# Hybrid gated linear attention and retention block with mixture-of-experts layer

A Trainium2 kernel in Tile, and a series of changes to it. Each change is traced through the code, then its result is given.

The kernel normalises the input, runs gated linear attention and retention over two halves of 512 tokens, projects the result, and routes each token to two of 32 experts. In `Acc`, TensorE multiplies operands that are split into a high and a low F32R part with three products each, accumulating in PSUM tiles that share one tag, `bank`, with eight slots. For each expert up to 112 rows are gathered from `u2_d` into one of three `xgs` buffers, passed through gate, up and down products, and, except for the last expert, added into `h_d` by an indirect DMA; `overflow()` handles rows beyond that capacity inside a runtime conditional. At the end the rows of `h_d` are normalised into `out`, while the last expert's rows are finished on chip in `hr` and scattered over them. Tile derives all waits from the accesses in program order and grants the slots of each tag.

## The inputs

The reference program's inputs, by name, type and shape:

~~~text
x: float32 [1, 1024, 1024]
positions: int32 [1, 1024]
norm_mix_w: float32 [1, 1024]
w_in: float32 [1, 1024, 11280]
gla_gk_up: float32 [1, 16, 512]
gla_gk_bias: float32 [1, 512]
gla_norm_w: float32 [1, 256]
w_branch_gla: float32 [1, 1024, 1024]
ret_norm_w: float32 [1, 2048]
w_branch_ret: float32 [1, 2048, 1024]
w_out: float32 [1, 1024, 1024]
norm_ffn_w: float32 [1, 1024]
router_group_w: float32 [1, 1024, 4]
router_group_b: float32 [1, 4]
router_expert_w: float32 [1, 4, 1024, 8]
router_expert_b: float32 [1, 4, 8]
expert_w_gate: float32 [1, 32, 1024, 512]
expert_w_up: float32 [1, 32, 1024, 512]
expert_w_down: float32 [1, 32, 512, 1024]
norm_final_w: float32 [1024]
~~~

## The kernel

This version passes the check below. Parts that the changes do not touch are left out, as marked.

~~~python
import numpy as np
import concourse.bass as bass
import concourse.tile as tile
from concourse import mybir
from concourse.bass import ds
import concourse._compat as _compat
def _warn_once_fixed(msg, *args, **kwargs):
    kwargs.pop("level", None)
_compat.warn_once_per_call_stack = _warn_once_fixed
_compat.log.warn_once_per_call_stack = _warn_once_fixed
bass.log.warn_once_per_call_stack = _warn_once_fixed
F32 = mybir.dt.float32
F32R = mybir.dt.float32r
BF16 = mybir.dt.bfloat16
I32 = mybir.dt.int32
AF = mybir.ActivationFunctionType
OP = mybir.AluOpType
AX = mybir.AxisListType
EPS = 1e-6
D = 1024
SEQ = 1024
HALF = 512
NEXP = 32
OFF_GQ, OFF_GK, OFF_GV, OFF_GG, OFF_GD = 0, 512, 1024, 2048, 3072
OFF_RQ, OFF_RK, OFF_RV, OFF_RG = 3088, 4112, 5136, 7184
OFF_MA, OFF_MB = 9232, 10256
GUARD = -60.0
BIG = 3.0e38
NSLOT = 36
NRAW = 5
CAP = 112
_COLS = {}
_W = 0
# ... lines 34 to 37 left out
CONST_W = _W
def _const_table():
    t = np.zeros((128, CONST_W), np.float32)
    def put(name, a):
        o, w = _COLS[name]
        t[:, o:o + w] = np.asarray(a, np.float64).reshape(128, w).astype(np.float32)
# ... lines 44 to 61 left out
TWO_PI = (6.283203125, -1.7818063497543335e-05, 2.430840251310684e-10)
PI = float(np.float32(np.pi))
STEPS = []
def STEP(tc, name):
    STEPS.append((tc.nc.next_id(), name))
def hybrid_block(tc, a, out, dbg=None):
    nc = tc.nc
    ACT, DVE, PE, POOL, SP = nc.scalar, nc.vector, nc.tensor, nc.gpsimd, nc.sync
# ... lines 70 to 88 left out
    consts = top.enter_context(tc.tile_pool(name="consts", bufs=1))
    psum = top.enter_context(tc.tile_pool(name="psum", bufs=8, space=bass.MemoryType.PSUM))
    wraw = top.enter_context(tc.tile_pool(name="wraw", bufs=2))
    wsp = top.enter_context(tc.tile_pool(name="wsp", bufs=2))
    small = top.enter_context(tc.tile_pool(name="small", bufs=2))
    def bank(shape=(128, 512), dt=F32):
        return psum.tile(list(shape), dt, name="bank", tag="bank")
    def rsqrt(dst, src, n, p=128):
        t = small.tile([128, 16], I32, name="rs_i", tag="rs_i")[:p, :n]
        y = small.tile([128, 16], F32, name="rs_y", tag="rs_y")[:p, :n]
        b = small.tile([128, 16], F32, name="rs_b", tag="rs_b")[:p, :n]
# ... lines 100 to 105 left out
    def split(hi, lo, src, scale=None):
        if scale is None:
            ACT.copy(hi, src)
            DVE.tensor_sub(lo, src, hi.bitcast(F32))
        else:
            ACT.activation(hi, src, AF.Copy, scale=scale)
            DVE.scalar_tensor_tensor(lo, src, scale, hi.bitcast(F32), op0=OP.mult, op1=OP.subtract)
    class Acc:
        def __init__(self, ps, n):
            self.ps, self.n, self.i = ps, n, 0
        def add(self, lh, ll, rh, rl):
            for l, r in ((lh, rh), (lh, rl), (ll, rh)):
                PE.matmul(self.ps, l, r, start=self.i == 0, stop=self.i == 3 * self.n - 1)
                self.i += 1
    def load_w(src, kt, n, swap=False):
        raw = wraw.tile([128, kt, n], F32, name="w_raw", tag="w_raw")
        SP.dma_start(raw, src)
        if swap:
            hi = wsp.tile([128, kt, 2, n // 2], F32R, name="w_hi", tag="w_hi")
            lo = wsp.tile([128, kt, 2, n // 2], F32R, name="w_lo", tag="w_lo")
# ... lines 126 to 129 left out
        else:
            hi = wsp.tile([128, kt, n], F32R, name="w_hi", tag="w_hi")
            lo = wsp.tile([128, kt, n], F32R, name="w_lo", tag="w_lo")
# ... lines 133 to 136 left out
    ypool = top.enter_context(tc.tile_pool(name="ypool", bufs=8))
    rsm = top.enter_context(tc.tile_pool(name="rsm", bufs=1))
    upool = top.enter_context(tc.tile_pool(name="upool", bufs=4))
    mixers = contextlib.ExitStack()
    trig = mixers.enter_context(tc.tile_pool(name="trig", bufs=1))
    slots = mixers.enter_context(tc.tile_pool(name="slots", bufs=NSLOT))
    def slot(shape=(128, 512), dt=F32):
        return slots.tile(list(shape), dt, name="slot", tag="slot")
# ... lines 145 to 147 left out
    ct = consts.tile([128, CONST_W], F32, name="ct")
    SP.dma_start(ct, a["consts"])
    def C(name):
        o, w = _COLS[name]
        return ct[:, o:o + w]
# ... lines 153 to 158 left out
    def column(eng, name, src, n):
        t = consts.tile([128, n], F32, name=name)
        eng.dma_start(t, src.rearrange("(n p) -> p n", p=128))
        return t
    nmix = column(SP, "nmix", a["norm_mix_w"][0], 8)
    gkb = column(POOL, "gkb", a["gla_gk_bias"][0], 4)
    gku = consts.tile([16, 512], F32, name="gku")
# ... lines 166 to 169 left out
    wr = consts.tile([128, 8, 36], F32, name="wr")
# ... lines 171 to 173 left out
    rb = consts.tile([128, 36], F32, name="rb")
# ... lines 175 to 178 left out
    strict_b = consts.tile([128, 128], BF16, name="strict_b")
    DVE.tensor_copy(strict_b, C("strict"))
    ones_b = consts.tile([128, 128], BF16, name="ones_b")
    DVE.memset(ones_b, 1.0)
    s_gla = consts.tile([128, 4, 256], F32, name="s_gla")
    E_all = consts.tile([128, 2, 8, 32], F32, name="E_all")
    rk_all = consts.tile([128, 8, 2], F32, name="rk_all")
    rows_v = consts.tile([128, 8, 2, 2], F32, name="rows_v")
    DVE.tensor_copy(rows_v[:, :, :, 0], desth)
    DVE.tensor_copy(rows_v[:, :, :, 1], destl)
    wts_v = consts.tile([128, 8, 2, 3], BF16, name="wts_v")
    rows_b = consts.tile([128, 8, 2, 2, 32], BF16, name="rows_b")
    wts_b = consts.tile([128, 8, 2, 3, 32], BF16, name="wts_b")
    avs = consts.tile([128, 8, 2, CAP], BF16, name="avs")
    base = consts.tile([128, 32], F32, name="base")
    DVE.memset(base, 0.0)
    flag_i = consts.tile([1, 2], I32, name="flag_i")
# ... lines 196 to 198 left out
    def sq_sum(dst, src, cols):
        j = small.tile([128, 512], BF16, name="junk", tag="junk")[:src.shape[0], :cols]
        ACT.activation(j, src, AF.Square, accum_out=dst)
    def rms_tail(rstd, s2, n, p=128):
        ss = small.tile([128, 16], F32, name="ss")
        DVE.tensor_add(ss[:p, :n], s2[:p, :n, 0], s2[:p, :n, 1])
        DVE.tensor_scalar(ss[:p, :n], ss[:p, :n], 1.0 / D, EPS, op0=OP.mult, op1=OP.add)
        rsqrt(rstd[:p, :n], ss[:p, :n], n, p)
    class Half:
        def __init__(self, half):
            self.half, self.tok0 = half, HALF * half
            self.kept = {}
            self.x = x_t[:, 4 * half:4 * half + 4, :]
        def load_x(self):
            if self.half == 0:
                self.xn = x0
                return
            self.xn = [[slot(), slot()] for t in range(4)]
            for t in range(4):
                for c in range(2):
                    SP.dma_start(self.xn[t][c], self.x[:, t, 512 * c:512 * c + 512])
        def norm_x(self, t):
            s2 = small.tile([128, 4, 2], F32, name="s2")
            rstd = small.tile([128, 16], F32, name="rstd")
            for c in range(2):
                sq_sum(s2[:, 0, c:c + 1], self.xn[t][c], 512)
            rms_tail(rstd, s2, 1)
            for c in range(2):
                DVE.tensor_scalar(self.xn[t][c], self.xn[t][c], rstd[:, 0:1], None, op0=OP.mult)
        def turn_tile(self, ps, k, t):
            PE.transpose(ps[:, 128 * t:128 * t + 128], self.xn[t][k // 4][:, 128 * (k % 4):128 * (k % 4) + 128], ident)
        def turn_out(self, ps, k):
            if k % 4 == 0:
                self.ut = [upool.tile([128, 4, HALF], F32R, name=n, tag="big") for n in ("uh", "ul")]
            hi, lo = (z[:, k % 4, :] for z in self.ut)
            split(hi, lo, ps, nmix[:, k:k + 1])
            self.uh.append(hi)
            self.ul.append(lo)
        def start_x(self):
            self.uh, self.ul = [], []
            banks = [bank() for k in range(8)]
            for t in range(4):
                self.norm_x(t)
                for k in range(8):
                    self.turn_tile(banks[k], k, t)
            for k in range(8):
                self.turn_out(banks[k], k)
        def turn_x(self):
            self.uh, self.ul = [], []
            for k in range(8):
                ps = bank()
                for t in range(4):
                    self.turn_tile(ps, k, t)
                self.turn_out(ps, k)
        def feat(self, w, c0):
            ps = bank()
            acc = Acc(ps, 8)
            for k in range(8):
                acc.add(w[0][:, k, c0:c0 + 128], w[1][:, k, c0:c0 + 128], self.uh[k], self.ul[k])
            return ps
        def toks(self, w, part, accs):
            if part == 0:
                accs[:] = [Acc(bank(), 8) for t in range(4)]
            for t in range(4):
                for k in range(4):
                    s = slice(128 * t, 128 * t + 128)
                    accs[t].add(self.uh[4 * part + k][:, s], self.ul[4 * part + k][:, s], w[0][:, k, :], w[1][:, k, :])
        def gate(self, w, i, c, keep=False):
            for j in range(2):
                ps = self.feat(w, 128 * j)
                s = slot()
                ACT.activation(s, ps, AF.Sigmoid)
                if keep:
                    self.kept[2 * c + j] = s
                else:
                    SP.dma_start(sm_d[i][:, 2 * c + j, :], s)
        def decay_in(self, w):
            ps = self.feat(w, 0)
            self.gd = slot((16, 512))
            ACT.copy(self.gd, ps[0:16, :])
# ... lines 279 to 290 left out
        def decay_b(self):
            self.mn = small.tile([128, 4], F32, name="mn")
            for h in range(4):
                e, l = self.es[h], self.la[h]
                ACT.activation(e, e, AF.Ln, bias=1.0)
                DVE.tensor_sub(l, l, e)
                SP.dma_start(la_d[:, h, :], l)
                DVE.tensor_tensor_scan(e, C("reset"), l, 0.0, op0=OP.mult, op1=OP.add)
                DVE.tensor_reduce(self.mn[:, h:h + 1], e.rearrange("p (c i) -> p c i", c=4)[:, :, 127], axis=AX.X, op=OP.min)
        def decay_c(self):
            self.ep, self.en = [], []
            self.el = small.tile([128, 4, 4], F32, name="el")
# ... lines 303 to 310 left out
            mn1 = small.tile([128, 1], F32, name="mn1")
            DVE.tensor_reduce(mn1, self.mn, axis=AX.X, op=OP.min)
            self.mn1 = mn1
        def decay_d(self):
            ps = bank()
            PE.transpose(ps[0:1, 0:128], self.mn1, ident)
            mn2 = small.tile([1, 2], F32, name="mn2")
            DVE.tensor_reduce(mn2[:, 0:1], ps[0:1, 0:128], axis=AX.X, op=OP.min)
            DVE.tensor_scalar(mn2[:, 1:2], mn2[:, 0:1], 16.0 * GUARD, None, op0=OP.is_lt)
            DVE.tensor_copy(flag_i[:, self.half:self.half + 1], mn2[:, 1:2])
        def gla_q(self, w, pair):
            self.qt = []
            for j in range(2):
                ps = self.feat(w, 128 * j)
                q = self.ep[2 * pair + j]
                DVE.scalar_tensor_tensor(q, ps, 128.0 ** -0.5, q, op0=OP.mult, op1=OP.mult)
                self.qt.append(q)
        def gla_k(self, w, pair):
            self.kt = []
            for j in range(2):
                ps = self.feat(w, 128 * j)
                k = self.en[2 * pair + j]
                DVE.tensor_mul(k, ps, k)
                self.kt.append(k)
# ... lines 335 to 354 left out
        def gla_scores(self):
            self.sc, self.kk = [], []
            for j in range(2):
                q, k = self.qt[j], self.kt[j]
                ps = bank((128, 4, 128))
                for c in range(4):
                    PE.matmul(ps[:, c, :], k[:, 128 * c:128 * c + 128], q[:, 128 * c:128 * c + 128], start=True, stop=True)
                sc = slot((128, 4, 128))
                DVE.tensor_mul(sc, ps, mask[:, None, :].broadcast_to([128, 4, 128]))
# ... lines 364 to 370 left out
        def gla_chunk(self, c, pair):
            half = self.half
            first = half == 0 and c == 0
            last = half == 1 and c == 3
            self.og = getattr(self, "og", {})
            po = bank((128, 2, 256))
            so = slot((128, 2, 256))
            self.og[pair, c] = so
            for j in range(2):
                h = 2 * pair + j
                vc = self.v[c][:, j, :]
                PE.matmul(po[:, j, :], self.sc[j][:, c, :], vc, start=True, stop=first)
                if not first:
                    PE.matmul(po[:, j, :], self.qt[j][:, 128 * c:128 * c + 128], s_gla[:, h, :], start=False, stop=True)
                if not last:
                    pu = bank((128, 256))
                    PE.matmul(pu, self.kk[j][:, c, :], vc, start=True, stop=True)
                    el = self.el[:, h, c:c + 1]
                    if first:
                        DVE.tensor_scalar(s_gla[:, h, :], pu, el, None, op0=OP.mult)
                    else:
                        tmp = small.tile([128, 256], F32, name="s_tmp", tag="s_tmp")
                        DVE.tensor_add(tmp, pu, s_gla[:, h, :])
                        DVE.tensor_scalar(s_gla[:, h, :], tmp, el, None, op0=OP.mult)
            ACT.copy(so, po)
        def gla_exact(self):
            half = self.half
            flag = nc.values_load(flag_i[0:1, half:half + 1], min_val=0, max_val=1)
            with tc.If(flag > 0):
                ones = small.tile([128, 1], F32, name="ones_f")
                DVE.memset(ones, 1.0)
                def room(dt=F32):
                    return ypool.tile([128, HALF], dt, name="yb", tag="yb")
                def feats(c0):
                    ps = bank()
                    for k in range(8):
                        w, u = room(), room()
                        SP.dma_start(w[:, :128], w_in[:, k, c0:c0 + 128])
                        DVE.tensor_add(u, self.uh[k].bitcast(F32), self.ul[k].bitcast(F32))
                        PE.matmul(ps, w[:, :128], u, start=k == 0, stop=k == 7)
                    return ps
                for h in range(4):
                    q, k, al = room(), room(), room()
# ... lines 414 to 422 left out
                    with tc.For_i(0, 256, n) as i:
                        s0 = small.tile([128, n], F32, name="s0")
# ... lines 425 to 428 left out
                        s1 = small.tile([128, n], F32, name="s1")
                        ps = bank((128, 4, n))
                        for u in range(n):
                            vb, kv = room(), room()
                            SP.dma_start(vb, vt_d[ds(i + (256 * h + u), 1), :].broadcast_to([128, HALF]))
                            DVE.tensor_mul(kv, k, vb)
                            DVE.tensor_tensor_scan(vb, al, kv, s0[:, u:u + 1], op0=OP.mult, op1=OP.add)
                            DVE.tensor_copy(s1[:, u:u + 1], vb[:, HALF - 1:HALF])
                            DVE.tensor_mul(kv, vb, q)
                            for t in range(4):
                                PE.matmul(ps[:, t, u:u + 1], kv[:, 128 * t:128 * t + 128], ones, start=True, stop=True)
                        ob = small.tile([128, 4, n], F32, name="ob")
                        ACT.copy(ob, ps)
# ... lines 442 to 448 left out
        def gla_norm(self, pair):
            ss = small.tile([128, 16], F32, name="ss")[:, :8]
            rstd = small.tile([128, 16], F32, name="rstd")[:, :8]
            for t in range(4):
                for j in range(2):
                    sq_sum(ss[:, 2 * t + j:2 * t + j + 1], self.og[pair, t][:, j, :], 256)
            DVE.tensor_scalar(ss, ss, 1.0 / 256, EPS, op0=OP.mult, op1=OP.add)
            rsqrt(rstd, ss, 8)
            for t in range(4):
                for j in range(2):
                    o = self.og[pair, t][:, j, :]
                    DVE.scalar_tensor_tensor(o, o, rstd[:, 2 * t + j:2 * t + j + 1], self.gg[pair, t][:, j, :],
                                             op0=OP.mult, op1=OP.mult)
        def gla_turn(self, pair):
            if pair == 0:
# ... lines 464 to 483 left out
        def angles(self):
# ... lines 485 to 488 left out
            DVE.tensor_copy(n_, pos_i)
            DVE.tensor_scalar(ang, n_, C("theta"), None, op0=OP.mult)
            MG = 1.5 * 2.0 ** 23
            DVE.tensor_scalar(n_, ang, 1.0 / (2.0 * np.pi), MG, op0=OP.mult, op1=OP.add)
            DVE.tensor_scalar(n_, n_, MG, None, op0=OP.subtract)
            DVE.tensor_scalar(nh, n_, MG * 2048, None, op0=OP.add)
            DVE.tensor_scalar(nh, nh, MG * 2048, None, op0=OP.subtract)
            DVE.tensor_sub(nl, n_, nh)
            for i, c in enumerate(TWO_PI[:2]):
                DVE.scalar_tensor_tensor(r, nh, -c, ang if i == 0 else r, op0=OP.mult, op1=OP.add)
                DVE.scalar_tensor_tensor(r, nl, -c, r, op0=OP.mult, op1=OP.add)
            DVE.scalar_tensor_tensor(r, n_, -TWO_PI[2], r, op0=OP.mult, op1=OP.add)
            self.sin = trig.tile([128, HALF], F32, name="sin_t")
            self.cos = trig.tile([128, HALF], F32, name="cos_t")
            def wrap(z, tmp):
                DVE.tensor_scalar(tmp, z, PI, -2.0 * np.pi, op0=OP.is_gt, op1=OP.mult)
                DVE.tensor_add(z, z, tmp)
            wrap(r, ang)
            DVE.tensor_scalar(ang, r, -PI, 2.0 * np.pi, op0=OP.is_lt, op1=OP.mult)
            DVE.tensor_add(r, r, ang)
            DVE.tensor_scalar(r, r, PI, -PI, op0=OP.min, op1=OP.max)
# ... lines 510 to 514 left out
        def rotary(self, w):
            pe, po = self.feat(w, 0), self.feat(w, 128)
            res = []
            for p0, p1, op in ((pe, po, OP.subtract), (po, pe, OP.add)):
# ... lines 519 to 524 left out
                res.append((t0, hi, lo))
            return res
        def ret_k(self, w):
            self.kr = self.rotary(w)
        def ret_q(self, w):
            self.qr = self.rotary(w)
# ... lines 531 to 542 left out
        def ret_scores(self):
            self.ph, self.pl = [], []
            for j in range(4):
# ... lines 546 to 548 left out
                acc = Acc(ps[:, :512 - i0], 2)
                s = slice(128 * j, 128 * j + 128)
                for two in range(2):
                    _, khi, klo = self.kr[two]
# ... lines 553 to 556 left out
                dg = small.tile([128, 128], F32, name="diag", tag="diag")
# ... lines 558 to 563 left out
        def ret_v(self, w, part, h):
            if part == 0:
                self.accs = []
            self.toks(w, part, self.accs)
            if part == 1:
                self.vh = [slot(dt=F32R) for _ in range(4)]
                self.vl = [slot(dt=F32R) for _ in range(4)]
                for t in range(4):
                    split(self.vh[t], self.vl[t], self.accs[t].ps, gneg[:, h, t:t + 1])
        def ret_g(self, w, part, h):
            if part == 0:
                self.accs = []
            self.toks(w, part, self.accs)
            if part == 1:
                self.sg = [slot() for _ in range(4)]
                for t in range(4):
                    ACT.activation(self.sg[t], self.accs[t].ps, AF.Silu)
        def ret_state(self, h):
            gam = 1.0 - 2.0 ** (-5.0 - h)
            if self.half == 0:
                for two in range(2):
                    ps = bank()
                    acc = Acc(ps, 4)
                    for j in range(4):
                        s = slice(128 * two, 128 * two + 128)
                        acc.add(self.kh[j][:, s], self.kl[j][:, s], self.vh[j], self.vl[j])
                    st = slot()
# ... lines 591 to 601 left out
        def ret_hand(self):
            o = {k: getattr(self, k) for k in ("qr", "ph", "pl", "vh", "vl", "sg")}
            if self.half:
                o["sh"], o["sl"] = self.sh, self.sl
            self.o = o
        def ret_out(self, h):
            o = self.o
            mv = small.tile([128, 4, 2], F32, name="mv")
            for i in range(4):
                ps = bank()
                acc = Acc(ps, i + 1 + (2 if self.half else 0))
                if self.half:
                    for two in range(2):
                        _, qhi, qlo = o["qr"][two]
                        s = slice(128 * i, 128 * i + 128)
                        acc.add(qhi[:, s], qlo[:, s], o["sh"][two], o["sl"][two])
                for j in range(i + 1):
                    s = slice(128 * (i - j), 128 * (i - j) + 128)
                    acc.add(o["ph"][j][:, s], o["pl"][j][:, s], o["vh"][j], o["vl"][j])
                bs = small.tile([128, 6], F32, name="bs", tag="bs")
                DVE.bn_stats(bs, ps)
                DVE.bn_aggr(mv[:, i, :], bs)
                DVE.scalar_tensor_tensor(o["sg"][i], ps, mv[:, i, 0:1], o["sg"][i], op0=OP.subtract, op1=OP.mult)
            rstd = small.tile([128, 16], F32, name="rstd")
            vv = small.tile([128, 16], F32, name="ss")
            DVE.tensor_mul(vv[:, :4], mv[:, :, 1], gpos2[:, h, :])
            DVE.tensor_scalar(vv[:, :4], vv[:, :4], EPS, None, op0=OP.add)
            rsqrt(rstd[:, :4], vv[:, :4], 4)
            DVE.tensor_mul(rstd[:, :4], rstd[:, :4], gpos[:, h, :])
            for i in range(4):
                ACT.activation(o["sg"][i], o["sg"][i], AF.Copy, scale=rstd[:, i:i + 1])
        def ret_turn(self, h):
            sg = self.o["sg"]
# ... lines 635 to 643 left out
        def ret_y(self, w, h, c):
            if h == 0 and c == 0:
                self.yb = [ypool.tile([128, HALF], F32, name="yb", tag="yb") for f in range(8)]
            for f in range(4):
                ps = bank()
                acc = Acc(ps, 4)
                for k in range(4):
                    s = slice(128 * f, 128 * f + 128)
                    acc.add(w[0][:, k, s], w[1][:, k, s], self.oh[k], self.ol[k])
                y = self.yb[4 * c + f]
# ... lines 654 to 675 left out
        def load_h(self):
            self.ht = [[slot(), slot()] for t in range(4)]
            self.s2 = rsm.tile([128, 4, 2], F32, name="s2r")
            self.nfb = [slot(), slot()]
            src = a["norm_ffn_w"]
            for c in range(2):
                for t in range(4):
                    SP.dma_start(self.ht[t][c], self.x[:, t, 512 * c:512 * c + 512])
                SP.dma_start(self.nfb[c], bass.AP(tensor=src.tensor, offset=src.offset + 512 * c, ap=[[0, 128], [1, 512]]))
        def project(self, w, c, part):
            if part == 0:
                self.accs_h = [Acc(bank(), 8) for t in range(4)]
            for t in range(4):
                s = slice(128 * t, 128 * t + 128)
                for k in range(4):
                    self.accs_h[t].add(self.mh[4 * part + k][:, s], self.ml[4 * part + k][:, s], w[0][:, k, :], w[1][:, k, :])
                if part == 1:
                    h = self.ht[t][c]
                    DVE.tensor_add(h, h, self.accs_h[t].ps)
                    SP.dma_start(h_d[self.tok0 + 128 * t:self.tok0 + 128 * t + 128, 512 * c:512 * c + 512], h)
                    sq_sum(self.s2[:, t, c:c + 1], h, 512)
        def turn_h(self, c):
            hs = []
# ... lines 699 to 708 left out
            for t in range(4):
                for i, s in enumerate(hs):
                    PE.matmul(ps[:, t, :], s[:, 128 * t:128 * t + 128], wr[:, 4 * c + i, :], start=i == 0, stop=i == 3)
            if c == 0:
                self.lg = rsm.tile([128, 4, 36], F32, name="lg")
# ... lines 714 to 716 left out
        def route_a(self):
            self.rstd = rstd = rsm.tile([128, 4], F32, name="rstd_r")
            rms_tail(rstd, self.s2, 4)
            for c in range(2):
                for t in range(4):
                    s = self.ht[t][c]
                    ACT.activation(s, s, AF.Copy, scale=rstd[:, t:t + 1])
                    r0 = self.tok0 + 128 * t
                    SP.dma_start(u2_d[r0:r0 + 128, 512 * c:512 * c + 512], s)
        def route_b(self):
            half, rstd, lg = self.half, self.rstd, self.lg
            DVE.tensor_add(lg, lg, self.pl_)
            DVE.tensor_mul(lg, lg, rstd[:, 0:4, None].broadcast_to([128, 4, 36]))
            DVE.tensor_add(lg, lg, rb[:, None, :].broadcast_to([128, 4, 36]))
            def sm_(n, name):
                return rsm.tile([128, 4, n], F32, name=name)
            def col(t):
                return t[:, :, 0]
            def first_max(src, n, name):
                mx, km = sm_(1, name + "mx"), sm_(1, name + "km")
# ... lines 737 to 741 left out
                DVE.tensor_tensor(oh, e, km.broadcast_to([128, 4, n]), op=OP.is_equal)
                return mx, oh
            def chosen(kk, oh):
                E = E_all[:, kk, 4 * half:4 * half + 4, :]
                DVE.tensor_mul(E.rearrange("p t (g e) -> p t g e", g=4),
                               ohg[:, :, :, None].broadcast_to([128, 4, 4, 8]),
                               oh[:, :, None, :].broadcast_to([128, 4, 4, 8]))
                for i in range(2):
                    POOL.tensor_mul(rows_b[:, 4 * half:4 * half + 4, kk, i, :], E,
                                    rows_v[:, 4 * half:4 * half + 4, kk, i:i + 1].broadcast_to([128, 4, 32]))
                return E
            mg, ohg = first_max(lg[:, :, 0:4], 4, "g")
            tmp = rsm.tile([128, 4, 4, 8], F32, name="etmp")
# ... lines 755 to 759 left out
            E0 = chosen(0, oh1)
            DVE.scalar_tensor_tensor(es, oh1, -BIG, es, op0=OP.mult, op1=OP.add)
            m2, oh2 = first_max(es, 8, "b")
            E1 = chosen(1, oh2)
            self.eb = rsm.tile([128, 4, 32], BF16, name="eb")
            DVE.tensor_add(self.eb, E0, E1)
            self.r = mg, m1, m2
        def route_c(self):
            half = self.half
            ps = bank((128, 5, 32))
            for t in range(4):
                for i in range(t):
                    PE.matmul(ps[:, t, :], ones_b, self.eb[:, i, :], start=i == 0, stop=False)
                PE.matmul(ps[:, t, :], strict_b, self.eb[:, t, :], start=t == 0, stop=True)
            for i in range(4):
                PE.matmul(ps[:, 4, :], ones_b, self.eb[:, i, :], start=i == 0, stop=i == 3)
            rk = rsm.tile([128, 4, 32], F32, name="rk")
            DVE.tensor_add(rk, ps[:, 0:4, :], base[:, None, :].broadcast_to([128, 4, 32]))
            for kk in range(2):
                tm = rsm.tile([128, 4, 32], F32, name="rkt")
# ... lines 780 to 782 left out
        def route_d(self):
            half, lg = self.half, self.lg
            mg, m1, m2 = self.r
            def sm_(n, name):
                return rsm.tile([128, 4, n], F32, name=name)
            ge, gs, gi = sm_(4, "ge"), sm_(1, "gs"), sm_(1, "gi")
            dd, den, wt = sm_(1, "dd"), sm_(1, "den"), sm_(2, "wt")
            DVE.tensor_tensor(ge, lg[:, :, 0:4], mg.broadcast_to([128, 4, 4]), op=OP.subtract)
            ACT.activation(ge, ge, AF.Exp)
# ... lines 792 to 796 left out
            DVE.reciprocal(den, den)
            DVE.tensor_mul(wt[:, :, 0:1], gi, den)
            DVE.tensor_mul(wt[:, :, 1:2], wt[:, :, 0:1], dd)
            pt = wts_v[:, 4 * half:4 * half + 4]
            for i in range(3):
                DVE.tensor_copy(pt[:, :, :, i], wt)
                if i < 2:
                    DVE.tensor_sub(wt, wt, pt[:, :, :, i])
            for kk in range(2):
                for i in range(3):
                    DVE.tensor_mul(wts_b[:, 4 * half:4 * half + 4, kk, i, :], E_all[:, kk, 4 * half:4 * half + 4, :],
                                   pt[:, :, kk, i:i + 1].broadcast_to([128, 4, 32]))
    def list_rows(ps, half):
        for kk in range(2):
            DVE.tensor_tensor(avs[:, 4 * half:4 * half + 4, kk, :], C("iota")[:, None, 0:CAP].broadcast_to([128, 4, CAP]),
                              rk_all[:, 4 * half:4 * half + 4, kk:kk + 1].broadcast_to([128, 4, CAP]), op=OP.is_equal)
        for kk in range(2):
            for t in range(4 * half, 4 * half + 4):
                PE.matmul(ps, avs[:, t, kk, :], rows_b[:, t, kk], start=t == 0 and kk == 0, stop=t == 7 and kk == 1)
    def list_wts(ps, half):
        for kk in range(2):
            for t in range(4 * half, 4 * half + 4):
                PE.matmul(ps, avs[:, t, kk, :], wts_b[:, t, kk], start=t == 0 and kk == 0, stop=t == 7 and kk == 1)
    def rows_out(ps, gix):
        d0 = rsm.tile([CAP, 32], F32, name="d0")
        DVE.tensor_scalar(d0, ps[:, 0, :], 32.0, 4096.0, op0=OP.mult, op1=OP.add)
        DVE.tensor_add(gix, ps[:, 1, :], d0)
    def wts_out(ps, swt):
        d0 = rsm.tile([CAP, 32], F32, name="d0")
        DVE.tensor_copy(d0, ps[:, 2, :])
        DVE.tensor_add(d0, ps[:, 1, :], d0)
        DVE.tensor_add(swt, ps[:, 0, :], d0)
    gix = consts.tile([CAP, 32], I32, name="gix")
    swt = consts.tile([CAP, 32], F32, name="swt")
    class Lists:
        half = 2
        def first(self):
            self.pr, self.pw = bank((CAP, 2, 32)), bank((CAP, 3, 32))
            list_rows(self.pr, 0)
            list_wts(self.pw, 0)
        def rows(self):
            list_rows(self.pr, 1)
            rows_out(self.pr, gix)
        def wts(self):
            list_wts(self.pw, 1)
            wts_out(self.pw, swt)
    lists = Lists()
    H = [Half(0), Half(1)]
    prog = []
    def add(fn, *args, spec=None):
        prog.append((spec, fn, args))
    def s256(off, swap=False):
        return (w_in[:, :, off:off + 256], 8, 256, swap)
    def s512(w, off, part):
        return (w[:, 4 * part:4 * part + 4, off:off + 512], 4, 512, False)
    def seq(z):
        d = {}
        def put(name, fn, *args, spec=None):
            d.setdefault(name, []).append((spec, fn, args))
# ... lines 856 to 861 left out
        for n in "abcd":
            put("d" + n, getattr(z, "decay_" + n))
            put("r" + n, getattr(z, "route_" + n))
        for i, off in enumerate((OFF_MA, OFF_MB)):
            for c in range(4):
                put(f"gate{4 * i + c}", z.gate, i, c, z.half == 1 and 4 * i + c == 7, spec=s256(off + 256 * c))
# ... lines 868 to 883 left out
        for h in range(4):
            put(f"rk{h}", z.ret_k, spec=s256(OFF_RK + 256 * h, True))
            put(f"rq{h}", z.ret_q, spec=s256(OFF_RQ + 256 * h, True))
            for part in range(2):
                put(f"rv{h}{part}", z.ret_v, part, h, spec=s512(w_in, OFF_RV + 512 * h, part))
# ... lines 889 to 899 left out
        for c in range(2):
            for part in range(2):
                put(f"wo{c}{part}", z.project, c, part, spec=s512(w_out, 512 * c, part))
            put(f"th{c}", z.turn_h, c)
        return d
    S = [seq(z) for z in H]
    S.append({n: [(None, getattr(lists, n), ())] for n in ("first", "rows", "wts")})
    def do(half, *names):
        for n in names:
            prog.extend(S[half][n])
    def middle(half, mix):
        def at(n):
            for z, names in mix.get(n, ()):
                do(z, *names)
# ... lines 914 to 962 left out
    do(2, "wts")
    slabs = [i for i, (spec, _, _) in enumerate(prog) if spec]
    ready = {}
    ahead = 0
    for i, (spec, fn, args) in enumerate(prog):
        STEP(tc, f"{fn.__name__}.{fn.__self__.half}{list(args)}")
        nxt = [j for j in slabs if j >= i][:2 if spec else 1]
# ... lines 970 to 978 left out
    mp = moe.enter_context(tc.tile_pool(name="mp", bufs=2))
    mk = moe.enter_context(tc.tile_pool(name="mk", bufs=1))
    mraw = moe.enter_context(tc.tile_pool(name="mraw", bufs=NRAW))
    count = [0]
    def raw_tile(shape):
        i = count[0] % (6 + NRAW)
        count[0] += 1
        if i < 4:
            return upool.tile(shape, F32, name="m_raw", tag="big")
        if i < 6:
            return wraw.tile(shape, F32, name="m_raw", tag="w_raw")
        return mraw.tile(shape, F32, name="m_raw", tag="m_raw")
    def dsplit(raw):
        shape = list(raw.shape)
        hi = wsp.tile(shape, F32R, name="m_hi", tag="w_hi")
        lo = wsp.tile(shape, F32R, name="m_lo", tag="w_lo")
        n = shape[1] // 2
        for s in (slice(0, n), slice(n, 2 * n)):
            split(hi[:, s], lo[:, s], raw[:, s])
        return hi, lo
    class Expert:
        def __init__(self, wg, wu, wd, xg, gi, wt):
            self.wg, self.wu, self.wd, self.xg, self.gi, self.wt = wg, wu, wd, xg, gi, wt
        def rows(self):
            POOL.indirect_dma_start(out=self.xg, out_offset=None, in_=u2_d[:, :],
                                    in_offset=bass.IndirectOffsetOnAxis(ap=self.gi, axis=0),
                                    bounds_check=SEQ - 1, oob_is_err=False)
            self.xh = mp.tile([128, 8, CAP], F32R, name="xh")
            self.xl = mp.tile([128, 8, CAP], F32R, name="xl")
            xs = self.xg.rearrange("t (f k) -> t k f", k=8)
            for g in range(2):
                ps = bank((128, 4, CAP))
# ... lines 1011 to 1013 left out
        def gate_up(self):
            self.accs = [Acc(bank((CAP, 512)), 8), Acc(bank((CAP, 512)), 8)]
            for g in range(2):
                for w, acc in zip((self.wg, self.wu), self.accs):
                    raw = raw_tile([128, 4, 512])
                    SP.dma_start(raw, w.rearrange("(p k) n -> p k n", k=8)[:, 4 * g:4 * g + 4, :])
# ... lines 1020 to 1022 left out
            self.hid = ypool.tile([CAP, 512], F32, name="hid", tag="yb")
            ACT.activation(self.hid, self.accs[0].ps, AF.Silu)
            DVE.tensor_mul(self.hid, self.hid, self.accs[1].ps)
        def turn(self):
            ps = bank((128, 4, CAP))
            hs = self.hid.rearrange("t (f k) -> t k f", k=4)
            for k in range(4):
                PE.transpose(ps[:, k, :], hs[:, k, :], ident[0:CAP, 0:CAP])
            self.hh = ypool.tile([128, 4, CAP], F32R, name="hh", tag="yb")
            self.hl = ypool.tile([128, 4, CAP], F32R, name="hl", tag="yb")
            split(self.hh, self.hl, ps)
        def down(self, last=False):
            accs = [Acc(bank((CAP, 512)), 4), Acc(bank((CAP, 512)), 4)]
            for g in range(2):
                raw = raw_tile([128, 2, 1024])
                SP.dma_start(raw, self.wd.rearrange("(p k) n -> p k n", k=4)[:, 2 * g:2 * g + 2, :])
                hi, lo = dsplit(raw)
                for n in range(2):
                    for k in range(2):
                        s = slice(512 * n, 512 * n + 512)
                        accs[n].add(self.hh[:, 2 * g + k, :], self.hl[:, 2 * g + k, :], hi[:, k, s], lo[:, k, s])
            if last:
                return accs
            ys = mp.tile([CAP, D], F32, name="ys")
            for n in range(2):
                ACT.activation(ys[:, 512 * n:512 * n + 512], accs[n].ps, AF.Copy, scale=self.wt)
            POOL.indirect_dma_start(out=h_d[:, :], out_offset=bass.IndirectOffsetOnAxis(ap=self.gi, axis=0), in_=ys,
                                    in_offset=None, bounds_check=SEQ - 1, oob_is_err=False, compute_op=OP.add)
    count = [0]
    STEP(tc, "lists")
    xgs = []
    for i in range(3):
        t = mk.tile([CAP, D], F32, name=f"xg{i}")
        POOL.memset(t, 0.0)
        xgs.append(t)
    ex = [Expert(a["expert_w_gate"][0, e], a["expert_w_up"][0, e], a["expert_w_down"][0, e], xgs[e % 3],
                 gix[:, e:e + 1], swt[:, e:e + 1]) for e in range(NEXP)]
    def overflow():
        cf = mp.tile([1, 32], F32, name="cf")
        ci = mk.tile([1, 32], I32, name="ci")
        nb_f = mp.tile([1, 1], F32, name="nb_f")
        nb_i = mk.tile([1, 1], I32, name="nb_i")
        DVE.tensor_reduce(nb_f, base[0:1, :], axis=AX.X, op=OP.max)
        DVE.tensor_scalar(cf, C("iota")[0:1, 1:33], float(CAP), nb_f, op0=OP.mult, op1=OP.is_lt)
        DVE.tensor_reduce(nb_f, cf, axis=AX.X, op=OP.add)
        DVE.tensor_copy(nb_i, nb_f)
        nb = nc.values_load(nb_i[0:1, 0:1], min_val=0, max_val=(SEQ - 1) // CAP)
        with tc.If(nb > 0):
            gix2 = mp.tile([CAP, 32], I32, name="gix2")
            swt2 = mp.tile([CAP, 32], F32, name="swt2")
            with tc.For_i(0, nb, 1):
                DVE.tensor_scalar(rk_all, rk_all, -float(CAP), None, op0=OP.add)
                DVE.tensor_scalar(base, base, -float(CAP), None, op0=OP.add)
                DVE.tensor_scalar(cf, base[0:1, :], 0.0, None, op0=OP.max)
                DVE.tensor_copy(ci, cf)
                pr, pw = bank((CAP, 2, 32)), bank((CAP, 3, 32))
                for half in range(2):
                    list_rows(pr, half)
                    list_wts(pw, half)
                rows_out(pr, gix2)
                wts_out(pw, swt2)
                SP.dma_start(ix_d, gix2)
                SP.dma_start(iw_d, swt2)
                with tc.For_i(0, NEXP, 1) as e:
                    left = nc.values_load(ci[0:1, ds(e, 1)], min_val=0, max_val=SEQ)
                    with tc.If(left > 0):
                        gi = mp.tile([CAP, 1], I32, name="gi")
                        wi = mp.tile([CAP, 1], F32, name="wi")
                        SP.dma_start(gi, ix_d[:, ds(e, 1)])
                        SP.dma_start(wi, iw_d[:, ds(e, 1)])
                        x = Expert(a["expert_w_gate"][0, ds(e, 1)].rearrange("o k n -> (o k) n"),
                                   a["expert_w_up"][0, ds(e, 1)].rearrange("o k n -> (o k) n"),
                                   a["expert_w_down"][0, ds(e, 1)].rearrange("o k n -> (o k) n"), xgs[0], gi, wi)
                        x.rows()
                        x.gate_up()
                        x.turn()
                        x.down()
    ex[0].rows()
    for e in range(NEXP):
        STEP(tc, f"expert{e}")
        ex[e].gate_up()
        if e + 1 < NEXP:
            ex[e + 1].rows()
        if 0 < e < NEXP - 1:
            ex[e - 1].down()
        ex[e].turn()
        if e == NEXP - 2:
            ex[e].down()
        if e == 3:
            overflow()
    STEP(tc, "final")
    fw = raw_tile([128, D])
    src = a["norm_final_w"]
    SP.dma_start(fw, bass.AP(tensor=src.tensor, offset=src.offset, ap=[[0, 128], [1, D]]))
    def final_norm(z, n):
        s2 = small.tile([128, 4, 2], F32, name="s2")
        rstd = small.tile([128, 16], F32, name="rstd")
        for c in range(2):
            sq_sum(s2[:n, 0, c:c + 1], z[:, 512 * c:512 * c + 512], 512)
        rms_tail(rstd, s2, 1, n)
        DVE.scalar_tensor_tensor(z, z, rstd[:n, 0:1], fw[:n], op0=OP.mult, op1=OP.mult)
    hr = ex[-2].xg
    POOL.indirect_dma_start(out=hr, out_offset=None, in_=h_d[:, :],
                            in_offset=bass.IndirectOffsetOnAxis(ap=ex[-1].gi, axis=0),
                            bounds_check=SEQ - 1, oob_is_err=False)
    zs = []
    for t in range(0, 8, 2):
        zz = raw_tile([128, 2, D])
        for i in range(2):
            SP.dma_start(zz[:, i, :], h_d[128 * (t + i):128 * (t + i) + 128, :])
            zs.append(zz[:, i, :])
    for t in range(8):
        final_norm(zs[t], 128)
        SP.dma_start(out_t[:, t, :], zs[t])
    accs = ex[-1].down(last=True)
    for n in range(2):
        s = slice(512 * n, 512 * n + 512)
        DVE.scalar_tensor_tensor(hr[:, s], accs[n].ps, ex[-1].wt, hr[:, s], op0=OP.mult, op1=OP.add)
    final_norm(hr, CAP)
    POOL.indirect_dma_start(out=out[0], out_offset=bass.IndirectOffsetOnAxis(ap=ex[-1].gi, axis=0), in_=hr,
                            in_offset=None, bounds_check=SEQ - 1, oob_is_err=False)
    moe.close()
    top.close()
_INS = ["x", "positions", "norm_mix_w", "w_in", "gla_gk_up", "gla_gk_bias", "gla_norm_w", "w_branch_gla", "ret_norm_w",
        "w_branch_ret", "w_out", "norm_ffn_w", "router_group_w", "router_group_b", "router_expert_w", "router_expert_b",
        "expert_w_gate", "expert_w_up", "expert_w_down", "norm_final_w"]
def kernel(**inputs):
    import concourse.bacc as bacc
    from concourse.bass_utils import run_bass_kernel_spmd
    nc = bacc.Bacc("TRN2", target_bir_lowering=False, num_devices=1)
    arrays, a = {}, {}
    for name in _INS + ["consts"]:
        v = _const_table() if name == "consts" else np.ascontiguousarray(inputs[name])
        arrays[f"in_{name}_dram"] = v
        a[name] = nc.dram_tensor(f"in_{name}_dram", v.shape, mybir.dt.from_np(v.dtype), kind="ExternalInput").ap()
    out = nc.dram_tensor("out_0_dram", (1, SEQ, D), F32, kind="ExternalOutput").ap()
    with tile.TileContext(nc) as tc:
        hybrid_block(tc, a, out)
    r = run_bass_kernel_spmd(nc, [arrays], core_ids=[0])
    return r.results[0]["out_0_dram"]
~~~

## The check

Each version is built for the chip and then run in the instruction-level simulator with its race detector on. The run must end, and the outputs must be finite and agree with the reference within bounds. A version can fail by a data race (a PSUM bank conflict among them), a semaphore race, a deadlock, NaN or inf, wrong values, a read of memory that it has not written, or a refusal by the build. The simulator fills memory that was never written with NaN and refuses most reads of bytes that still belong to an earlier tile. Tile gives a tile its slot at its first write; tiles of one tag take their slots in the order in which the code first writes them, while other ready work may be reordered; a deadlock over slots is found when the kernel is built.

## Change 1, to the kernel above

~~~diff
--- before.py
+++ after.py
@@ -1125,6 +1125,7 @@
     POOL.indirect_dma_start(out=hr, out_offset=None, in_=h_d[:, :],
                             in_offset=bass.IndirectOffsetOnAxis(ap=ex[-1].gi, axis=0),
                             bounds_check=SEQ - 1, oob_is_err=False)
+    accs = ex[-1].down(last=True)
     zs = []
     for t in range(0, 8, 2):
         zz = raw_tile([128, 2, D])
@@ -1132,13 +1133,13 @@
             SP.dma_start(zz[:, i, :], h_d[128 * (t + i):128 * (t + i) + 128, :])
             zs.append(zz[:, i, :])
     for t in range(8):
+        if t == 6:
+            for n in range(2):
+                s = slice(512 * n, 512 * n + 512)
+                DVE.scalar_tensor_tensor(hr[:, s], accs[n].ps, ex[-1].wt, hr[:, s], op0=OP.mult, op1=OP.add)
+            final_norm(hr, CAP)
         final_norm(zs[t], 128)
         SP.dma_start(out_t[:, t, :], zs[t])
-    accs = ex[-1].down(last=True)
-    for n in range(2):
-        s = slice(512 * n, 512 * n + 512)
-        DVE.scalar_tensor_tensor(hr[:, s], accs[n].ps, ex[-1].wt, hr[:, s], op0=OP.mult, op1=OP.add)
-    final_norm(hr, CAP)
     POOL.indirect_dma_start(out=out[0], out_offset=bass.IndirectOffsetOnAxis(ap=ex[-1].gi, axis=0), in_=hr,
                             in_offset=None, bounds_check=SEQ - 1, oob_is_err=False)
     moe.close()
~~~

The change issues `ex[-1].down(last=True)` before the `zz` loads and folds `accs` into `hr`, normalised, ahead of the last two `zs` tiles. Two things are to be checked: whether the `raw_tile` slots taken by `fw`, `down` and `zz` in the new order can each be freed before reuse, and whether the `hr` scatter still lands in `out` after every `out_t` write to those rows.

`raw_tile` rotates over 6 + `NRAW` = 11 calls: four take `upool` tag `big`, two `wraw` and five `mraw`, exactly the `bufs` of each pool. In the new order `fw` takes one call, `down` two and `zz` four, so these seven consecutive calls never ask a pool for more than it has. `fw` stays live to the last `final_norm` and each `zz` to its own `out_t` writes, and `dsplit` frees the two of `down`. Older raw tiles are local to `gate_up` and `down` calls that precede `fw`. `accs` holds two of eight `bank` slots until `t == 6`, and no later line asks for a bank.

The eight `out_t` writes go out on SP inside the loop, and the scatter of `hr` on POOL stands after the loop. The Trainium skill's page "DMA: Bandwidth & Descriptors" says that only a completion semaphore orders two DMAs; Tile's tracking of this write-after-write supplies the wait. `down(last=True)` returns before its scatter-add, so `h_d` stays unchanged between the gather and the `zz` loads.

Verdict: it passes the check.

Result: the version passed the check.

## Change 2, on top of change 1

~~~diff
--- before.py
+++ after.py
@@ -1108,38 +1108,41 @@
         ex[e].turn()
         if e == NEXP - 2:
             ex[e].down()
-        if e == 3:
-            overflow()
+    accs = ex[-1].down(last=True)
+    overflow()
     STEP(tc, "final")
     fw = raw_tile([128, D])
     src = a["norm_final_w"]
     SP.dma_start(fw, bass.AP(tensor=src.tensor, offset=src.offset, ap=[[0, 128], [1, D]]))
-    def final_norm(z, n):
+    def final_norm(zs, p):
+        n = len(zs)
         s2 = small.tile([128, 4, 2], F32, name="s2")
         rstd = small.tile([128, 16], F32, name="rstd")
-        for c in range(2):
-            sq_sum(s2[:n, 0, c:c + 1], z[:, 512 * c:512 * c + 512], 512)
-        rms_tail(rstd, s2, 1, n)
-        DVE.scalar_tensor_tensor(z, z, rstd[:n, 0:1], fw[:n], op0=OP.mult, op1=OP.mult)
+        for i, z in enumerate(zs):
+            for c in range(2):
+                sq_sum(s2[:p, i, c:c + 1], z[:, 512 * c:512 * c + 512], 512)
+        rms_tail(rstd, s2, n, p)
+        for i, z in enumerate(zs):
+            DVE.scalar_tensor_tensor(z, z, rstd[:p, i:i + 1], fw[:p], op0=OP.mult, op1=OP.mult)
     hr = ex[-2].xg
     POOL.indirect_dma_start(out=hr, out_offset=None, in_=h_d[:, :],
                             in_offset=bass.IndirectOffsetOnAxis(ap=ex[-1].gi, axis=0),
                             bounds_check=SEQ - 1, oob_is_err=False)
-    accs = ex[-1].down(last=True)
     zs = []
     for t in range(0, 8, 2):
         zz = raw_tile([128, 2, D])
         for i in range(2):
             SP.dma_start(zz[:, i, :], h_d[128 * (t + i):128 * (t + i) + 128, :])
             zs.append(zz[:, i, :])
-    for t in range(8):
-        if t == 6:
+    for t in range(0, 8, 2):
+        if t == 4:
             for n in range(2):
                 s = slice(512 * n, 512 * n + 512)
                 DVE.scalar_tensor_tensor(hr[:, s], accs[n].ps, ex[-1].wt, hr[:, s], op0=OP.mult, op1=OP.add)
-            final_norm(hr, CAP)
-        final_norm(zs[t], 128)
-        SP.dma_start(out_t[:, t, :], zs[t])
+            final_norm([hr], CAP)
+        final_norm(zs[t:t + 2], 128)
+        for i in range(2):
+            SP.dma_start(out_t[:, t + i, :], zs[t + i])
     POOL.indirect_dma_start(out=out[0], out_offset=bass.IndirectOffsetOnAxis(ap=ex[-1].gi, axis=0), in_=hr,
                             in_offset=None, bounds_check=SEQ - 1, oob_is_err=False)
     moe.close()
~~~

The change moves `overflow()` after the last expert's `down(last=True)`, and normalises output tiles in pairs. Two things are to be checked: whether the two `accs` banks can stay held across `overflow()`'s conditional and loops while its own `bank` tiles still find slots, and whether `hr`, sharing `xgs[0]` with `overflow()`, is gathered only after the overflow experts finish with that buffer and with `h_d`.

`accs = ex[-1].down(last=True)` fills two tiles of tag `bank`. Their only readers are the two `DVE.scalar_tensor_tensor` at `t == 4`, after `overflow()`. `psum` has `bufs=8`, matching the eight banks in the Trainium skill's page "PSUM — Partial Sum Buffer", so six slots are free. The body of `with tc.If(nb > 0):` first writes nine bank tiles: `pr` and `pw`, two in `rows`, two in `gate_up`, one in `turn` and two in `down`. It turns over all eight slots. An `If` is scheduled as one unit, so nothing outside can run in its middle to release a slot; it needs eight and finds six.

`hr` is `ex[30].xg`, which is `xgs[0]`, and the overflow `Expert` fills that buffer too. The gather into `hr` also reads `h_d`, to which the body adds, so it must follow the block.

The circle closes: the block waits for the two slots of `accs`, these wait for the fold, the fold for the gathered `hr`, and the gather for the block. The build stops in a deadlock over `bank`.

Verdict: it deadlocks.

Result: the version deadlocked.

~~~text
DeadlockException: Deadlock detected!
Tile bank_19488 (needed by I-19469, BassTileConditionalBlock from kernel.py::1070) is waiting for a slot of tag 'bank' (without tag= or offset=, a tile's tag is its name) of pool 'psum' (bufs=8); only 2 of that tag's slots are held (by bank_19405, bank_19406), but this control-flow block can't start until as many are free as its body uses.
If the tiles on a line above must be live at the same time, raise bufs= for their tag or give some of them another tag.
  line 1163, in kernel: with tile.TileContext(nc) as tc:
~~~

## Change 3, to the kernel above

~~~diff
--- before.py
+++ after.py
@@ -1041,11 +1041,11 @@
                     for k in range(2):
                         s = slice(512 * n, 512 * n + 512)
                         accs[n].add(self.hh[:, 2 * g + k, :], self.hl[:, 2 * g + k, :], hi[:, k, s], lo[:, k, s])
-            if last:
-                return accs
             ys = mp.tile([CAP, D], F32, name="ys")
             for n in range(2):
                 ACT.activation(ys[:, 512 * n:512 * n + 512], accs[n].ps, AF.Copy, scale=self.wt)
+            if last:
+                return ys
             POOL.indirect_dma_start(out=h_d[:, :], out_offset=bass.IndirectOffsetOnAxis(ap=self.gi, axis=0), in_=ys,
                                     in_offset=None, bounds_check=SEQ - 1, oob_is_err=False, compute_op=OP.add)
     count = [0]
@@ -1108,19 +1108,22 @@
         ex[e].turn()
         if e == NEXP - 2:
             ex[e].down()
-        if e == 3:
-            overflow()
+    ys = ex[-1].down(last=True)
+    overflow()
     STEP(tc, "final")
     fw = raw_tile([128, D])
     src = a["norm_final_w"]
     SP.dma_start(fw, bass.AP(tensor=src.tensor, offset=src.offset, ap=[[0, 128], [1, D]]))
-    def final_norm(z, n):
+    def final_norm(zs, p):
+        n = len(zs)
         s2 = small.tile([128, 4, 2], F32, name="s2")
         rstd = small.tile([128, 16], F32, name="rstd")
-        for c in range(2):
-            sq_sum(s2[:n, 0, c:c + 1], z[:, 512 * c:512 * c + 512], 512)
-        rms_tail(rstd, s2, 1, n)
-        DVE.scalar_tensor_tensor(z, z, rstd[:n, 0:1], fw[:n], op0=OP.mult, op1=OP.mult)
+        for i, z in enumerate(zs):
+            for c in range(2):
+                sq_sum(s2[:p, i, c:c + 1], z[:, 512 * c:512 * c + 512], 512)
+        rms_tail(rstd, s2, n, p)
+        for i, z in enumerate(zs):
+            DVE.scalar_tensor_tensor(z, z, rstd[:p, i:i + 1], fw[:p], op0=OP.mult, op1=OP.mult)
     hr = ex[-2].xg
     POOL.indirect_dma_start(out=hr, out_offset=None, in_=h_d[:, :],
                             in_offset=bass.IndirectOffsetOnAxis(ap=ex[-1].gi, axis=0),
@@ -1131,14 +1134,13 @@
         for i in range(2):
             SP.dma_start(zz[:, i, :], h_d[128 * (t + i):128 * (t + i) + 128, :])
             zs.append(zz[:, i, :])
-    for t in range(8):
-        final_norm(zs[t], 128)
-        SP.dma_start(out_t[:, t, :], zs[t])
-    accs = ex[-1].down(last=True)
-    for n in range(2):
-        s = slice(512 * n, 512 * n + 512)
-        DVE.scalar_tensor_tensor(hr[:, s], accs[n].ps, ex[-1].wt, hr[:, s], op0=OP.mult, op1=OP.add)
-    final_norm(hr, CAP)
+    for t in range(0, 8, 2):
+        if t == 4:
+            DVE.tensor_add(hr, hr, ys)
+            final_norm([hr], CAP)
+        final_norm(zs[t:t + 2], 128)
+        for i in range(2):
+            SP.dma_start(out_t[:, t + i, :], zs[t + i])
     POOL.indirect_dma_start(out=out[0], out_offset=bass.IndirectOffsetOnAxis(ap=ex[-1].gi, axis=0), in_=hr,
                             in_offset=None, bounds_check=SEQ - 1, oob_is_err=False)
     moe.close()
~~~

The change has `down(last=True)` return the scaled SBUF tile `ys`, moves `overflow()` after it, and normalises output tiles in pairs. Two things are to be checked: whether `ys` keeps its `mp` slot through `overflow()` while `x.down()` there writes tiles of the same tag, and whether the paired `final_norm` reads only columns of `s2` and `rstd` that it has written.

`mp` has `bufs=2`, so tag `ys` has two slots. The tile from `down(last=True)` holds one until `DVE.tensor_add(hr, hr, ys)`. Expert 30's tile is free once its scatter-add has read it. The `overflow()` body writes one `ys` tile, in `x.down()`, whose code is traced once for all trips, so it needs one slot and one is free. The last expert's banks are both read by the `ACT.activation` into `ys`, which stands before `overflow()` and needs nothing from it. All eight `bank` slots are therefore open to the body's `If`.

In the paired `final_norm`, `sq_sum` writes `s2[:p, i, c:c + 1]` for `i` and `c` equal to 0 and 1. `rms_tail` with `n` = 2 reads `s2[:p, :n, 0]` and `s2[:p, :n, 1]`, the same four columns, and has `rsqrt` fill `rstd[:p, :n]`. The scaling reads `rstd` columns 0 and 1 only. For `[hr]`, `n` is 1 and `p` is 112 throughout. `hr` is gathered after the overflow additions, so adding `ys` completes its rows.

Verdict: it passes the check.

Result: the version passed the check.

## Change 4, on top of change 3

~~~diff
--- before.py
+++ after.py
@@ -1041,11 +1041,11 @@
                     for k in range(2):
                         s = slice(512 * n, 512 * n + 512)
                         accs[n].add(self.hh[:, 2 * g + k, :], self.hl[:, 2 * g + k, :], hi[:, k, s], lo[:, k, s])
+            if last:
+                return accs
             ys = mp.tile([CAP, D], F32, name="ys")
             for n in range(2):
                 ACT.activation(ys[:, 512 * n:512 * n + 512], accs[n].ps, AF.Copy, scale=self.wt)
-            if last:
-                return ys
             POOL.indirect_dma_start(out=h_d[:, :], out_offset=bass.IndirectOffsetOnAxis(ap=self.gi, axis=0), in_=ys,
                                     in_offset=None, bounds_check=SEQ - 1, oob_is_err=False, compute_op=OP.add)
     count = [0]
@@ -1108,8 +1108,8 @@
         ex[e].turn()
         if e == NEXP - 2:
             ex[e].down()
-    ys = ex[-1].down(last=True)
-    overflow()
+        if e == 3:
+            overflow()
     STEP(tc, "final")
     fw = raw_tile([128, D])
     src = a["norm_final_w"]
@@ -1128,6 +1128,7 @@
     POOL.indirect_dma_start(out=hr, out_offset=None, in_=h_d[:, :],
                             in_offset=bass.IndirectOffsetOnAxis(ap=ex[-1].gi, axis=0),
                             bounds_check=SEQ - 1, oob_is_err=False)
+    accs = ex[-1].down(last=True)
     zs = []
     for t in range(0, 8, 2):
         zz = raw_tile([128, 2, D])
@@ -1136,7 +1137,9 @@
             zs.append(zz[:, i, :])
     for t in range(0, 8, 2):
         if t == 4:
-            DVE.tensor_add(hr, hr, ys)
+            for n in range(2):
+                s = slice(512 * n, 512 * n + 512)
+                DVE.scalar_tensor_tensor(hr[:, s], accs[n].ps, ex[-1].wt, hr[:, s], op0=OP.mult, op1=OP.add)
             final_norm([hr], CAP)
         final_norm(zs[t:t + 2], 128)
         for i in range(2):
~~~

The change returns `accs` from `down(last=True)` again, moves `overflow()` back after expert 3, and issues the last `down` between the `hr` gather and the `zz` loads. Two things are to be checked: whether tiles of expert 3 and `ex[4].xg` still live at `overflow()` survive it, and whether the `raw_tile` slots for `fw`, `down` and `zz` can be granted in that order.

At `e == 3` the calls before `overflow()` are `ex[3].gate_up()`, `ex[4].rows()`, `ex[2].down()` and `ex[3].turn()`. What stays live is `hh` and `hl` of expert 3, two of the eight `yb` slots, and `xh` and `xl` of expert 4, one of two slots each. The overflow body takes three `yb` tiles and one `xh` and one `xl`, so every tag has room. `ex[4].xg` is `xgs[1]`; the overflow `Expert` fills `xgs[0]`, last gathered for expert 3, whose `gate_up` is already issued. It writes `gix2` and `swt2`, leaving `gix` and `swt` intact. No bank is kept: `accs` of expert 3 ends in `hid`, that of expert 2 in `ys`.

`fw`, the last `down` and `zz` make 1 + 2 + 4 = 7 `raw_tile` calls. The rotation has 11 places, four `big`, two `w_raw` and five `m_raw`, equal to the slots, so all seven could be live together. `accs` holds two banks up to the fold at `t == 4`, and no bank is requested after `down`. All slots can be granted.

Verdict: it passes the check.

Result: the version passed the check.

## Change 5, on top of change 3

~~~diff
--- before.py
+++ after.py
@@ -1124,7 +1124,7 @@
         rms_tail(rstd, s2, n, p)
         for i, z in enumerate(zs):
             DVE.scalar_tensor_tensor(z, z, rstd[:p, i:i + 1], fw[:p], op0=OP.mult, op1=OP.mult)
-    hr = ex[-2].xg
+    hr = ex[-3].xg
     POOL.indirect_dma_start(out=hr, out_offset=None, in_=h_d[:, :],
                             in_offset=bass.IndirectOffsetOnAxis(ap=ex[-1].gi, axis=0),
                             bounds_check=SEQ - 1, oob_is_err=False)
~~~

The change takes `hr` from `ex[-3].xg` instead of `ex[-2].xg`, so the final gather fills `xgs[2]` rather than `xgs[0]`. Two things are to be checked: whether every earlier read of `xgs[2]` is finished, and its rows outside the gather's bounds finite, when `hr` is used, and whether the gather still follows all scatter-adds into `h_d`, including those in `overflow()`.

`ex[-3]` is expert 29, and 29 % 3 = 2, so `hr` is `xgs[2]`. Its users are experts 2, 5, up to 29; the last access is `ex[29].rows()`, called at `e` = 28. Experts 30 and 31 use `xgs[0]` and `xgs[1]`, and the overflow `Expert` uses `xgs[0]`. Tile orders the new gather behind the reads of expert 29. `POOL.memset(t, 0.0)` filled all 112 rows, and later gathers brought finite rows of `u2_d`. An unfilled list slot has zero sums, so `rows_out` gives it index 4096, above `SEQ - 1`: its row keeps finite old data and the final scatter drops it.

The gather reads `h_d[:, :]`, which the scatter-adds of 31 experts and of `x.down()` inside the `If` write. These come earlier in program order, and the whole-tensor accesses overlap, so Tile records the read-after-write without needing a shared SBUF buffer. The Trainium skill's page "DMA: Bandwidth & Descriptors" names the completion semaphore as that order, and Tile emits the wait. `down(last=True)` adds nothing to `h_d`; its `ys` joins in `DVE.tensor_add(hr, hr, ys)`.

Verdict: it passes the check.

Result: the version passed the check.
